# A change to a kernel

A Trainium2 kernel in raw Bass. Each change is traced through the code before it is run; then its result is given, and at the end why.

## The inputs

From the reference program:

~~~python
D_MODEL = 1024
BATCH = 1
SEQ = 256
DEPTH = 1
DEC_BATCH = 8
DEC_SEQ = 8
PAST_LEN = 1024
PAGE_SIZE = 128
HEAD_DIM = 64
N_FOX_HEADS = 8
N_MOBA_HEADS = 8
FOX_WIDTH = N_FOX_HEADS * HEAD_DIM
MOBA_WIDTH = N_MOBA_HEADS * HEAD_DIM
IN_WIDTH = 3 * FOX_WIDTH + N_FOX_HEADS + 3 * MOBA_WIDTH
FOX_QBLOCK = 128
MOBA_BLOCK = 256
MOBA_TOPK = 3
MOBA_QCHUNK = 16
T5_BUCKETS = 32
T5_MAX_DIST = 128
N_GROUPS = 4
EXPERTS_PER_GROUP = 8
N_EXPERTS = N_GROUPS * EXPERTS_PER_GROUP
TOPK_IN_GROUP = 2
D_EXPERT = D_MODEL // 4
MOE_ROW_BLOCK = 128
RMS_EPS = 1e-6
kernel_name = 'hymba_fox_moba_hmoe_decode_step'
~~~

The reference program's inputs, by name, type and shape:

~~~text
x_prompt: float32 [1, 256, 1024]
x_sample: float32 [8, 8, 1024]
cache_fox_k: float32 [1, 80, 128, 8, 64]
cache_fox_v: float32 [1, 80, 128, 8, 64]
cache_fox_logf: float32 [1, 80, 128, 8]
cache_moba_k: float32 [1, 80, 128, 8, 64]
cache_moba_v: float32 [1, 80, 128, 8, 64]
page_table: int32 [8, 8]
c_prompt: float32 [1, 1024]
c_sample: float32 [8, 1024]
w_ada: float32 [1, 1024, 6144]
b_ada: float32 [1, 6144]
g_attn: float32 [1, 1024]
w_in: float32 [1, 1024, 3080]
b_forget: float32 [1, 8]
g_out_fox: float32 [1, 512]
g_out_moba: float32 [1, 512]
t5_bias: float32 [32, 8]
w_out: float32 [1, 1024, 1024]
g_ffn: float32 [1, 1024]
w_router_group: float32 [1, 1024, 4]
b_router_group: float32 [1, 4]
w_router_expert: float32 [1, 1024, 32]
b_router_expert: float32 [1, 32]
w1: float32 [1, 32, 1024, 256]
w3: float32 [1, 32, 1024, 256]
w2: float32 [1, 32, 256, 1024]
g_final: float32 [1024]
~~~

## The kernel

This version passes the check below. Parts that the changes do not touch are left out, as marked.

~~~python
from contextlib import ExitStack
import numpy as np
import concourse.bass as bass
from concourse import mybir
F32 = mybir.dt.float32
I32 = mybir.dt.int32
U32 = mybir.dt.uint32
ALU = mybir.AluOpType
ACT = mybir.ActivationFunctionType
AX = mybir.AxisListType
P = 128
D = 1024
KC = D // P
NP = 256
NB = 8
NQ = 8
NS = NB * NQ
NT = NP + NS
TILES = [(0, P), (P, P), (2 * P, NS)]
H = 8
HD = 64
W = H * HD
# ... lines 23 to 25 left out
NSEQ = NB + 1
# ... lines 27 to 29 left out
NE = NG * EPG
DE = 256
FC = DE // P
BLK = 64
ASSIGN = 2 * NT
SORTED = ASSIGN + BLK
MAXOV = (ASSIGN - 1) // BLK
BUCKETS = 32
MOD_SHIFT1, MOD_SCALE1, MOD_GATE1, MOD_SHIFT2, MOD_SCALE2, MOD_GATE2 = range(6)
CONST = {}
_at = 0
for _n, _w in [("ident", P), ("ones", P), ("half0", P), ("half1", P), ("causal", 2 * P), ("before", P),
               ("block_id", 2), ("block_no", 4), ("iota32", NE), ("iota_ov", MAXOV),
               ("suf_lo", P), ("suf_same", P), ("suf_page", P), ("own_mask", NS), ("neg_prefix", NS)]:
    if _n == "suf_lo":
        NCONST = _at
# ... lines 46 to 48 left out
REV = 256
FWD = 144
WROW = 384 + NQ + FWD
# ... lines 52 to 84 left out
def trunk_kernel(nc, ins, outs):
    (x_prompt, x_sample, cache_fox_k, cache_fox_v, cache_fox_logf, cache_moba_k, cache_moba_v, page_table,
     c_prompt, c_sample, w_ada, b_ada, g_attn, w_in, b_forget, g_out_fox, g_out_moba, t5_bias, w_out, g_ffn,
     w_rg, b_rg, w_re, b_re, w1, w3, w2, g_final, consts, dist_onehot, seq_onehot) = ins
# ... lines 89 to 93 left out
    scr_y = nc.dram_tensor("scr_y", ((NE + MAXOV) * BLK, D), F32).ap()
    with ExitStack() as ctx:
# ... lines 96 to 99 left out
        RS = 3
        SLOT = 8 * D
        ES = 4
        ESLOT = 2 * KC * DE + FC * D
        ring = sb("ring", [P, RS * SLOT])
# ... lines 105 to 112 stand in the diff
        xh = sb("xh", [P, 2 * KC * NT])
        xT = xh[:, 0:KC * NT].rearrange("p (k t) -> p k t", k=KC)
        hT = xh[:, KC * NT:].rearrange("p (k t) -> p k t", k=KC)
        oT = hT
        cst = sb("cst", [P, NCONST])
        def const(name, rows=P):
            a, b = CONST[name]
            return cst[0:rows, a:b] if a < NCONST else early[0:rows, a - NCONST:b - NCONST]
        ident, ones = const("ident"), const("ones")
        modT = sb("modT", [P, 6 * KC, NSEQ])
        parT = sb("parT", [P, 72])
# ... lines 124 to 127 left out
        t5 = sb("t5", [BUCKETS, H])
        t5_far = sb("t5_far", [P, H])
        rstd = sb("rstd", [P, NT])
        lfT = sb("lfT", [H, NT])
        lft = sb("lft", [P, 3, H])
        table = sb("table", [1, NB * PAGES], I32)
        def region(a, n):
            return work[:, a:a + n]
# ... lines 136 to 142 left out
        pr_pt = region(13056, 2 * 384).rearrange("p (a n) -> p a n", a=2)
# ... lines 144 to 149 left out
        logf_tb = region(16896, 512)
        suffix = region(17408, 512)
# ... lines 152 to 160 stand in the diff
        h_sort = region(0, KC * SORTED).rearrange("p (k t) -> p k t", k=KC)
        h_tok = region(5632, 3 * D).rearrange("p (t d) -> p t d", t=3)
# ... lines 163 to 165 left out
        y_st = region(14336, 2 * D).rearrange("p (a d) -> p a d", a=2)
        h_cur = region(16384, 2 * KC * BLK).rearrange("p (a k t) -> p a k t", a=2, k=KC)
# ... lines 168 to 170 left out
        gfin = region(8704, D)
        y_a = region(0, 3 * D).rearrange("p (t d) -> p t d", t=3)
# ... lines 173 to 178 stand in the diff
        mx_b = sb("mx_b", [P, P])
# ... lines 180 to 221 left out
        ov_tab = rt[0:1, 234:252].rearrange("p (a n) -> p a n", a=2)
# ... lines 223 to 230 stand in the diff
        nov_i = sb("nov_i", [1, 1], I32)
        assert MAXOV == 9
        ps = [ctx.enter_context(nc.psum_tensor(f"ps{i}", [P, 512], F32)) for i in range(8)]
        ring_in = [sem(f"ring_in{i}") for i in range(RS)]
        ring_free = [sem(f"ring_free{i}") for i in range(RS)]
        exp_in = [sem(f"exp_in{i}") for i in range(ES)]
# ... lines 237 to 253 stand in the diff
            def __init__(self, c, turn=None):
# ... lines 255 to 266 left out
            def in_slot(self, more):
# ... lines 268 to 276 stand in the diff
                return qkT[:, d, :], ps[r % 4][:, 0:NT], HD ** -0.5 if d // 4 % 2 == 0 else 1.0
# ... lines 278 to 280 left out
        def tok_evac(r):
# ... lines 282 to 307 stand in the diff
                vd = slot[u.slot][:, 4096:].rearrange("p (q t n) -> p q t n", q=2, t=4)
# ... lines 309 to 322 left out
            sp.wait_ge(ring_free[1], 8)
# ... lines 324 to 331 stand in the diff
                    sp.wait_ge(ring_free[s], n)
                load_expert(e, e, None, exp_in[e])
# ... lines 334 to 341 stand in the diff
                    sp.wait_ge(exp_free[k], turn + 1)
                    load_expert_dyn(turn * ES + ES + k, k, exp_in[k])
            sp.wait_ge(S["tabs"], 1)
# ... lines 345 to 353 left out
        def _(pool):
# ... lines 355 to 409 left out
            pool.wait_ge(S["tabs"], 1)
            def block_columns(e, par, first):
                r = pool.value_load(start_i[0:1, bass.ds(e, 1)], min_val=0, max_val=ASSIGN)
# ... lines 413 to 432 stand in the diff
            with pool.If(nov > 0):
# ... lines 434 to 443 stand in the diff
                                        bass.IndirectOffsetOnAxis(posu[0:n, t:t + 1], 0)
                                        ).then_inc(S["gather_a"], 16)
                pool.indirect_dma_start(y_b3[t][0:n, :], None, scr_y,
                                        bass.IndirectOffsetOnAxis(posu[0:n, 3 + t:4 + t], 0)
# ... lines 448 to 457 stand in the diff
                at += n
            act.dma_start(x_tok[:, 0:2, :], x_prompt[0].rearrange("(t p) d -> p t d", p=P)).then_inc(x_in, 16)
            act.dma_start(x_tok[0:NS, 2, :], x_sample.rearrange("b i d -> (b i) d")).then_inc(x_in, 16)
# ... lines 461 to 466 left out
            act.dma_start(brow[:, NG:], b_re.partition_broadcast(P).rearrange("p o n -> p (o n)")
                          ).then_inc(small_in, 16)
            act.dma_start(bfg[:], b_forget.rearrange("o h -> h o")).then_inc(small_in, 16)
            act.dma_start(t5[:], t5_bias).then_inc(small_in, 16)
# ... lines 471 to 476 stand in the diff
                act.wait_ge(S["x_tp"], k + 1)
                nc.scalar.copy(xT[:, k, :], ps[k % 4][:, 0:NT]).then_inc(S["x_ev_a"], 1)
            for k in range(KC):
                act.wait_ge(*((S["x_ev_a"], k // 2 + 1) if k % 2 == 0 else (S["x_ev_v"], k // 2 + 1)))
# ... lines 481 to 488 stand in the diff
            act.wait_ge(S["fg_v"], 3)
            nc.scalar.activation(work[0:H, 16000:16000 + NT], work[0:H, 16000:16000 + NT], ACT.Ln
                                 ).then_inc(S["fg_a"], 1)
            for r in range(0, 22, 2):
                act.wait_ge(S["proj_mm"], r + 1)
                dst, src, scale = proj_evac(r)
# ... lines 495 to 519 left out
            act.dma_start(o_fl_p[0, 0].rearrange("(t p) h -> p t h", p=P), lft[:, 0:2, :]).then_inc(S["out_dma"], 16)
            act.dma_start(o_fl_s[0].rearrange("b i h -> (b i) h"), lft[0:NS, 2, :]).then_inc(S["out_dma"], 16)
            act.wait_ge(S["f_ready"], 2)
# ... lines 523 to 528 stand in the diff
            act.wait_ge(S["w_dma"], 16)
# ... lines 530 to 535 left out
            for t in range(4):
                act.dma_start(ft[96:128, 1, :, t, :], shifted(384 + NQ + P - 32 * t, 32, NQ)
                              ).then_inc(S["own_dma"], 16)
            for b in range(NB):
# ... lines 540 to 545 stand in the diff
                    a, b = (0, P) if j == 0 else (P, 3 * P)
                    last = nc.scalar.activation(pr_s[:, n % 2, a:b], pr_s[:, n % 2, a:b], ACT.Exp,
# ... lines 548 to 553 left out
                nc.scalar.activation(p_tile[:, u.par, :], p_tile[:, u.par, :], ACT.Exp).then_inc(S["p_exp"], 1)
# ... lines 555 to 585 left out
            for r in range(6):
                act.wait_ge(S["gt_mm"], r + 1)
                t, hf = r // 2, r % 2
                n = TILES[t][1]
                nc.scalar.copy(g_tok[0:n, t, 512 * hf:512 * hf + 512], ps[4 + r % 2][0:n, :]).then_inc(S["gt_ev"], 1)
            act.wait_ge(S["onehot"], 6)
# ... lines 592 to 624 stand in the diff
            act.wait_ge(S["fin_v"], 2)
            act.dma_start(y_prompt[0].rearrange("(t p) d -> p t d", p=P)[:, 0], x_tok2[:, 0, :]
                          ).then_inc(S["fin_out"], 16)
# ... lines 628 to 633 left out
        def _(v):
            chain = [0]
            def link(ins):
                chain[0] += 1
                ins.then_inc(S["vl"], 1)
                v.wait_ge(S["vl"], chain[0])
# ... lines 640 to 645 left out
            bias_rows = work[0:H, 17408:17408 + WROW]
            nc.vector.memset(bias_rows, NEG).then_inc(S["t5_ev"], 1)
            v.wait_ge(S["head_tp"], 2)
# ... lines 649 to 658 stand in the diff
            rms = [0]
            def inv_rms(dst, src, n):
                ts(dst, src, 1.0 / n, EPS, ALU.mult, ALU.add).then_inc(S["var_done"], 1)
                rms[0] += 1
                v.wait_ge(S["sqrt_done"], rms[0])
                link(nc.vector.reciprocal(dst, dst))
            def normed(dst, src):
                return tt(dst, src, rstd[:].unsqueeze(1).broadcast_to([P, KC, NT]), ALU.mult)
            def modulate(x, m_scale, m_shift, signal):
                sv = x[:, :, NP:].rearrange("p k (b i) -> p k b i", b=NB)
# ... lines 669 to 672 left out
                for k in range(KC):
# ... lines 674 to 693 stand in the diff
            ts(lfT[:], ps[4][0:H, 0:NT], bfg[:, 0:1], None, ALU.add).then_inc(S["fg_v"], 1)
            v.wait_ge(S["fg_v"], 1)
            stt(az, lfT[:], -1.0, lfT[:], ALU.mult, ALU.max).then_inc(S["fg_v"], 1)
            def proj_round(r):
                v.wait_ge(S["proj_mm"], r + 1)
                dst, src, scale = proj_evac(r)
# ... lines 700 to 707 left out
            nc.vector.tensor_tensor_scan(f_cum[:, 0:P], const("ones", H), lfT[:, 0:P], 0.0, ALU.mult, ALU.add
                                         ).then_inc(S["f_ready"], 1)
            v.wait_ge(S["f_ready"], 1)
# ... lines 711 to 716 stand in the diff
            nc.vector.tensor_copy(lft[:, 0:2, :], ps[6][:, 0:2 * H].rearrange("p (t h) -> p t h", t=2))
            nc.vector.tensor_copy(lft[0:NS, 2, :], ps[6][0:NS, 2 * H:3 * H]).then_inc(S["lf_ev"], 1)
# ... lines 719 to 723 left out
                nc.vector.tensor_copy(k_out[0:n, g, t, :], ps[4 + r % 2][0:n, :]).then_inc(S["ktok_ev"], 1)
# ... lines 725 to 741 left out
            nc.vector.tensor_copy(suffix.rearrange("p (c h t) -> p c t h", c=16, h=H),
                                  ps[5][:, :].rearrange("p (c t h) -> p c t h", c=16, t=4)
# ... lines 744 to 758 stand in the diff
            link(tt(fox_tab, const("causal").unsqueeze(1).broadcast_to([P, H, NP]), fox_tab, ALU.subtract))
            v.wait_ge(S["w_dma"], 32)
# ... lines 761 to 781 left out
                nc.vector.tensor_copy(oT[rows, n // 2, 0:NP], ps[4 + n % 2][rows, 0:NP]).then_inc(S["pr_out"], 1)
# ... lines 783 to 790 left out
            sv = s_tile.rearrange("p (q h t i) -> p q h t i", q=2, h=H, t=4)
# ... lines 792 to 797 left out
            def unit_scores(u, nxt, prev):
# ... lines 799 to 804 left out
                bank = ps[u.par]
# ... lines 806 to 812 left out
                    tt(s_tile, bank[:, :], far_tab, ALU.add).then_inc(S["s_added"], 1)
# ... lines 814 to 860 left out
                tt(p_half[:], p_tile[:, u.par, 0:256], p_tile[:, u.par, 256:512], ALU.add).then_inc(S["p_add"], 1)
# ... lines 862 to 893 left out
            for k in range(KC):
                v.wait_ge(S["wo_mm"], k + 1)
                bank = ps[2 + k % 4]
# ... lines 897 to 946 left out
                nc.vector.tensor_copy(dst, src).then_inc(S["v_moe"], 1)
# ... lines 948 to 987 left out
            nc.vector.tensor_copy(nov_i[:], ov_hi[:, NE - 1:NE]).then_inc(S["tabs"], 1)
            v.wait_ge(S["iota_done"], 1)
            for t, (_, n) in enumerate(TILES):
                ts(place1[0:n, t, :], iota_s[0:n, :], slots[0:n, 0, t:t + 1], None, ALU.is_equal
                   ).then_inc(S["onehot"], 1)
# ... lines 993 to 998 stand in the diff
                nc.vector.tensor_copy(h_sort[:, k, 512:ASSIGN], ps[2 * (k % 2) + 1][:, 0:ASSIGN - 512]
                                      ).then_inc(S["sort_v"], 1)
            v.wait_ge(S["g2_tp"], 1)
            nc.vector.tensor_copy(g2_row[:, 0:512], ps[6][0:NSEQ, :])
# ... lines 1003 to 1011 stand in the diff
                    st().then_inc(hid_sig, 1)
# ... lines 1013 to 1016 left out
                nc.vector.tensor_copy(y_st[0:BLK, par, 512:], ps[3 + 2 * par][0:BLK, :]).then_inc(S["y_ev_v"], 1)
# ... lines 1018 to 1034 left out
                    nc.vector.tensor_copy(y_st[0:BLK, 0, 512:], ps[3][0:BLK, :]).then_inc(S["y_ev_v"], 1)
# ... lines 1036 to 1039 left out
            for t, (_, n) in enumerate(TILES):
# ... lines 1041 to 1051 left out
                v.wait_ge(S["fin_v"], 2 * t + 1)
                stt(x, x, ss_f[0:n, t:t + 1], gfin[0:n, :], ALU.mult, ALU.mult).then_inc(S["fin_v"], 1)
# ... lines 1054 to 1068 stand in the diff
                    pe.wait_ge(S["x_ev_a" if k % 2 == 0 else "x_ev_v"], (k - 4) // 2 + 1)
                for t, (t0, n) in enumerate(TILES):
                    last = tp(ps[k % 4][:, t0:t0 + n], x_tok[0:n, t, k * P:(k + 1) * P], const("ident", n)[:, 0:n])
                last.then_inc(S["x_tp"], 1)
            def sum_squares(bank, src, chunks, sig, base, done, freed=None):
                for j, k in enumerate(chunks):
                    pe.wait_ge(sig, base + k + 1)
                    last = mm(ps[bank][:, 0:NT], ones, src[:, k, :], start=(j == 0), stop=(j == len(chunks) - 1))
# ... lines 1077 to 1106 stand in the diff
                for k in range(KC):
                    if transposed:
# ... lines 1109 to 1116 left out
                last.then_inc(S["proj_mm"], 1)
            pe.wait_ge(S["f_ready"], 2)
# ... lines 1119 to 1138 stand in the diff
                    rows = slice(64 * (h % 2), 64 * (h % 2) + 64)
                    last = mm(ps[2 * g + h % 2][0:NS, h // 2 * NS:(h // 2 + 1) * NS], qkT[rows, 8 * g + 4 + h // 2, NP:],
# ... lines 1141 to 1146 left out
            bank = ps[5][:, :].rearrange("p (c t h) -> p c t h", c=16, t=4)
            mm(ps[5][:, :], const("suf_lo"), logf_raw, start=True, stop=False)
            mm(ps[5][:, :], const("suf_same"), logf_tb, start=False, stop=False)
# ... lines 1150 to 1155 stand in the diff
                rows, c = head_rows(n)
# ... lines 1157 to 1170 left out
            def prompt_pv(n):
                rows, _ = head_rows(n)
# ... lines 1173 to 1179 stand in the diff
                mm(o[rows, 0:P], v_tok[:, n // H, 0, cols], pr_pt[:, n % 2, 0:P], start=True, stop=True)
# ... lines 1181 to 1218 left out
                mm(o, ones, p_tile[:, u.par, 512:576], start=False, stop=True).then_inc(S["lsum"], 1)
# ... lines 1220 to 1260 left out
            wv = slot[1].rearrange("p (k e) -> p k e", k=KC)
# ... lines 1262 to 1275 left out
            for r in range(12):
                src = (xT, hT)[r // 6]
                t, hf = r % 6 // 2, r % 2
# ... lines 1279 to 1314 left out
            for r in range(6):
                t, hf = r // 2, r % 2
                t0, n = TILES[t]
                if r >= 2:
                    pe.wait_ge(S["gt_ev"], r - 1)
                mm(ps[4 + r % 2][0:n, :], seq_oh[:, t0:t0 + n], g2_row[:, 512 * hf:512 * hf + 512],
# ... lines 1321 to 1337 stand in the diff
                last.then_inc(freed, 1)
            def step_hidden(e, k, turn):
                pe.wait_ge(exp_in[k], turn * 48 + 48)
                pe.wait_ge(S["hx"], e + 1)
                if not (isinstance(e, int) and e < 2):
# ... lines 1343 to 1362 stand in the diff
            nov = pe.value_load(nov_i[0:1, 0:1], min_val=0, max_val=MAXOV)
            with pe.If(nov > 0):
                with pe.Fori(0, nov) as i:
                    pe.wait_ge(S["ov_in"], i * 48 + 48)
# ... lines 1367 to 1372 stand in the diff
_INS = ['x_prompt', 'x_sample', 'cache_fox_k', 'cache_fox_v', 'cache_fox_logf', 'cache_moba_k', 'cache_moba_v',
# ... lines 1374 to 1392 left out
~~~

## The check

Each version is built for the chip and then run in the instruction-level simulator with its race detector on. The run must end, and the outputs must be finite and agree with the reference within bounds. A version can fail by a data race, a semaphore race, a deadlock, NaN or inf, wrong values, a read of memory that it has not written, or a refusal by the build. The simulator fills memory that was never written with NaN and refuses most reads of bytes that still belong to an earlier tile. The race detector takes semaphore waits and drains, with what follows from them, as order. Queue order serves between TensorE's matmuls and transposes, except in the row-tile case below; on another engine it does not order a compute instruction's write after an earlier compute instruction's read, whatever the distance. It also counts as data races, when nothing orders them, two engines on one PSUM bank and 32-partition quadrant, reads included; two matmuls from different row tiles of one tiling mode into one bank and quadrant; and two Pool instructions in which different Q7 cores both read or both write the same 16 partitions, the cores being counted from each operand's start partition. A wait on an engine's compute instruction covers its earlier compute instructions. Most reads of SBUF or PSUM bytes last written under another tensor's name are refused, padding included.

## Change 1, to the kernel above

~~~diff
--- before.py
+++ after.py
@@ -105,8 +105,7 @@
         slot = [ring[:, i * SLOT:(i + 1) * SLOT] for i in range(RS)]
         eplace = [0, 3, 1, 2]
         eslot = [ring[:, i * ESLOT:(i + 1) * ESLOT] for i in eplace]
-        w1_of = [s[:, 0:KC * DE].rearrange("p (k n) -> p k n", k=KC) for s in eslot]
-        w3_of = [s[:, KC * DE:2 * KC * DE].rearrange("p (k n) -> p k n", k=KC) for s in eslot]
+        w13_of = [s[:, 0:2 * KC * DE].rearrange("p (k n) -> p k n", k=KC) for s in eslot]
         w2_of = [s[:, 2 * KC * DE:].rearrange("p (k n) -> p k n", k=FC) for s in eslot]
         work = sb("work", [P, 19456])
         early = work[:, 13824:13824 + NEARLY]
@@ -152,9 +151,10 @@
         far_tab = region(17920, 512)
         own = region(18432, 1024).rearrange("p (g h t) -> p g h t", g=2, h=H)
         x_tok = region(10240, 3 * D).rearrange("p (t d) -> p t d", t=3)
+        ada_row = [work[0:NSEQ, 4096:4096 + D].rearrange("p (a n) -> p a n", a=2),
+                   xh[0:NSEQ, KC * NT:KC * NT + D].rearrange("p (a n) -> p a n", a=2)]
         c_row, c_sig = work[0:NSEQ, 0:D], work[0:NSEQ, D:2 * D]
         par_row = work[0:72, 2 * D:2 * D + P]
-        silu_cT = region(3600, KC * NSEQ).rearrange("p (k s) -> p k s", k=KC)
         dist_oh = work[0:BUCKETS, 3 * D:3 * D + REV + FWD]
         sq1 = region(0, KC * NT).rearrange("p (k t) -> p k t", k=KC)
         sq = region(14336, KC * NT).rearrange("p (k t) -> p k t", k=KC)
@@ -173,6 +173,7 @@
         y_b = region(3 * D, 2 * D + D // 2)
         y_b3 = [region(3072, D), region(4096, D), region(17408, D)]
         small = sb("small", [P, 640])
+        silu_cT = small[:, 560:560 + KC * NSEQ].rearrange("p (k s) -> p k s", k=KC)
         gt_sum = small[:, 0:128]
         eq4 = small[:, 128:384]
         mx_a = region(16064, 256)
@@ -223,8 +224,9 @@
         ov_a = work[0:1, 8704:8704 + 9 * 32].rearrange("p (j n) -> p j n", j=9)
         ov_b = work[0:1, 8704 + 288:8704 + 576].rearrange("p (j n) -> p j n", j=9)
         mr = [rstd[:], region(16896, NT)]
-        e_sig = region(18752, 4 * BLK).rearrange("p (a n) -> p a n", a=2)
-        hid = region(19008, 4 * BLK).rearrange("p (a n) -> p a n", a=2)
+        e_sig = work[0:BLK, 17408:17408 + 2 * DE].rearrange("p (a n) -> p a n", a=2)
+        hid = region(17408 + 2 * DE, 2 * DE).rearrange("p (a n) -> p a n", a=2)
+        hid_t = region(18752, 2 * FC * BLK).rearrange("p (a f t) -> p a f t", a=2, f=FC)
         ov_st = rt[0:1, 252:253]
         start_i = sb("start_i", [1, NE], I32)
         ov_i = sb("ov_i", [1, 2 * MAXOV], I32)
@@ -237,17 +239,16 @@
         exp_free = [sem(f"exp_free{i}") for i in range(ES)]
         table_in, cst_in, c_in, par_in, x_in, small_in = [sem(n) for n in (
             "table_in", "cst_in", "c_in", "par_in", "x_in", "small_in")]
-        names = """c_exp c_silu head_tp head_ev x_tp x_ev_a x_ev_v sq_done ssq_done var_done sqrt_done rs_done
-            mod_ev h_done fg_mm fg_v fg_a fg_done proj_mm proj_a proj_v ktok_tp ktok_ev kout_dma out_dma
-            lf_tp lf_ev f_ready f_dma t5_mm t5_ev w_dma tab_dma own_init own_dma ownm_done own_mm own_done
-            logf_in logf_pre suf_mm suf_done ftab_ready pr_smm pr_max pr_exp pr_norm pr_tp pr_pt pr_pv pr_out
-            qrep_a qrep_p qcur_init qcur scores kt_ready s_added gt_ready gate_mm max_part max_t diag max_bc
-            p_sub p_exp p_add lsum pv o_done own_cp vl vlc vlp hx
-            osq ossq on_done wo_mm wo_done sq2 ssq2 h2_done r_mm lg_ready sel_exp sel_rdy rank_mm tabs
-            onehot iota_done htok_tp htok_ev g2_tp g2_ev gt_mm gt_ev sort_mm sort_a sort_v
-            h_mm h_exp hid y_mm y_ev_a y_ev_v y_dma0 y_dma1 v_moe x2tok_done
-            ov_in ov_free ov_hx ov_h ov_exp ov_hid ov_y ov_ea ov_ev ov_dma v_ov gather_a gather_b gf_in
-            zero_set zero_dma fin_sq fin_sqrt fin_v fin_out seq_in pad_done r_a""".split()
+        names = """c_exp c_silu ada_half ada_mm ada_row mod_tp head_tp head_ev x_tp x_ev_a x_ev_v sq_done ssq_done
+            var_done sqrt_done mod_ev h_done fg_mm fg_v fg_a proj_mm proj_a proj_v ktok_tp ktok_ev out_dma
+            lf_tp lf_ev f_ready f_dma t5_mm t5_ev w_dma tab_dma own_init own_dma own_mm own_done logf_in
+            logf_pre suf_mm suf_done pr_smm pr_max pr_exp pr_norm pr_tp pr_pt pr_pv pr_out qrep_a qrep_p
+            qcur_init qcur scores kt_ready s_added gt_ready gate_mm max_part max_t diag max_bc p_sub p_exp
+            p_add lsum pv o_done vl vlc vlp hx osq ossq on_done wo_mm wo_done sq2 ssq2 h2_done r_mm
+            lg_ready sel_rdy rank_mm tabs onehot iota_done htok_tp htok_ev g2_tp g2_ev gt_mm gt_ev sort_mm
+            sort_a sort_v h_mm h_exp hid hid_tp hid_t y_mm y_ev_a y_ev_v y_dma0 y_dma1 v_moe ov_in ov_hx
+            ov_h ov_exp ov_hid ov_y gather_a gather_b gf_in zero_set zero_dma fin_sq fin_sqrt fin_v fin_out
+            seq_in pad_done r_a""".split()
         S = {n: sem(n) for n in names}
         block = ctx.enter_context(nc.Block())
         class Unit:
@@ -268,9 +269,9 @@
                 n = self.c // RS + more
                 return n if self.turn is None else self.turn * 2 + n
         NU = 2 * NB
-        PROJ = ([(True, 6, j * P, j) for j in range(8)]
-                + [(False, 7, 0, (0, t)) for t in range(3)] + [(True, 7, W + j * P, 8 + j) for j in range(4)]
-                + [(True, 8, j * P, 12 + j) for j in range(4)] + [(False, 8, W, (1, t)) for t in range(3)])
+        PROJ = ([(True, 2, j * P, j) for j in range(8)]
+                + [(False, 3, 0, (0, t)) for t in range(3)] + [(True, 3, W + j * P, 8 + j) for j in range(4)]
+                + [(True, 4, j * P, 12 + j) for j in range(4)] + [(False, 4, W, (1, t)) for t in range(3)])
         def proj_evac(r):
             transposed, _, _, d = PROJ[r]
             if transposed:
@@ -282,26 +283,37 @@
             t, hf = r % 6 // 2, r % 2
             n = TILES[t][1]
             return (x_tok2, h_tok)[r // 6][0:n, t, 512 * hf:512 * hf + 512], ps[4 + r % 4][0:n, :]
-        WLOADS = [3, 4, 3]
+        ADA_AT = [0, 1, 5, 6, 7, 8]
+        WIN_AT = {2: [(0, 1024)], 3: [(1024, 512), (1544, 512)], 4: [(2056, 1024)]}
+        WLOADS = [4, 3, 3]
         def unit_loads(u):
             n = 16 * (WLOADS[u.slot] + 2 * PAGES * (u.c // RS + 1))
             return n if u.turn is None else u.turn * (2 * 16 * 2 * PAGES) + n
+        def ada_full(r):
+            n = ADA_AT[r // 2]
+            return (S["ada_mm"], r // 2 + 1) if r % 2 == 0 else (ring_free[n % RS], n // RS + 1)
         @block.sync
         def _(sp):
+            sp.dma_start(c_row[0:1, :], c_prompt).then_inc(c_in, 16)
+            sp.dma_start(c_row[1:NSEQ, :], c_sample).then_inc(c_in, 16)
+            sp.dma_start(cst[:], consts[:, 0:NCONST]).then_inc(cst_in, 16)
             ada = w_ada[0].rearrange("(k p) e -> p k e", p=P)
-            for n in range(6):
+            win = w_in[0].rearrange("(k p) e -> p k e", p=P)
+            for n in range(9):
                 if n >= RS:
                     sp.wait_ge(ring_free[n % RS], n // RS)
-                sp.dma_start(slot[n % RS].rearrange("p (k e) -> p k e", k=KC),
-                             ada[:, :, n * D:(n + 1) * D]).then_inc(ring_in[n % RS], 16)
-            win = w_in[0].rearrange("(k p) e -> p k e", p=P)
-            for n, cols in ((6, [(0, 1024)]), (7, [(1024, 512), (1544, 512)]), (8, [(2056, 1024)])):
-                sp.wait_ge(ring_free[n % RS], n // RS)
-                at = 0
-                for c0, w in cols:
-                    sp.dma_start(slot[n % RS].rearrange("p (k e) -> p k e", k=KC)[:, :, at:at + w],
-                                 win[:, :, c0:c0 + w]).then_inc(ring_in[n % RS], 16)
-                    at += w
+                sv = slot[n % RS].rearrange("p (k e) -> p k e", k=KC)
+                if n in WIN_AT:
+                    at = 0
+                    for c0, w in WIN_AT[n]:
+                        sp.dma_start(sv[:, :, at:at + w], win[:, :, c0:c0 + w]).then_inc(ring_in[n % RS], 16)
+                        at += w
+                elif n == 0:
+                    sp.dma_start(sv[:, :, 0:512], ada[:, :, 0:512]).then_inc(S["ada_half"], 16)
+                    sp.dma_start(sv[:, :, 512:], ada[:, :, 512:D]).then_inc(ring_in[0], 16)
+                else:
+                    m = ADA_AT.index(n)
+                    sp.dma_start(sv, ada[:, :, m * D:(m + 1) * D]).then_inc(ring_in[n % RS], 16)
             sp.wait_ge(table_in, 16)
             def load_unit(u):
                 kd = slot[u.slot][:, 0:4096].rearrange("p (a n) -> p a n", a=PAGES)
@@ -324,8 +336,8 @@
             sp.dma_start(slot[1].rearrange("p (k e) -> p k e", k=KC),
                          w_out[0].rearrange("(k p) e -> p k e", p=P)).then_inc(ring_in[1], 16)
             def load_expert(e, k, s, inc):
-                sp.dma_start(w1_of[k], w1[0, e].rearrange("(k p) n -> p k n", p=P)).then_inc(inc, 16)
-                sp.dma_start(w3_of[k], w3[0, e].rearrange("(k p) n -> p k n", p=P)).then_inc(inc, 16)
+                sp.dma_start(w13_of[k][:, :, 0:DE], w1[0, e].rearrange("(k p) n -> p k n", p=P)).then_inc(inc, 16)
+                sp.dma_start(w13_of[k][:, :, DE:], w3[0, e].rearrange("(k p) n -> p k n", p=P)).then_inc(inc, 16)
                 sp.dma_start(w2_of[k], w2[0, e].rearrange("(k p) n -> p k n", p=P)).then_inc(inc, 16)
             for e, need in ((0, [(0, 9)]), (1, [(2, 8)]), (2, [(0, 9), (1, 9)]), (3, [(1, 9), (2, 8)])):
                 for s, n in need:
@@ -334,8 +346,8 @@
             def expert_at(w, e, pat):
                 return w[0, bass.ds(e, 1)].rearrange(pat, p=P)
             def load_expert_dyn(e, k, inc):
-                sp.dma_start(w1_of[k], expert_at(w1, e, "o (k p) n -> p (o k) n")).then_inc(inc, 16)
-                sp.dma_start(w3_of[k], expert_at(w3, e, "o (k p) n -> p (o k) n")).then_inc(inc, 16)
+                sp.dma_start(w13_of[k][:, :, 0:DE], expert_at(w1, e, "o (k p) n -> p (o k) n")).then_inc(inc, 16)
+                sp.dma_start(w13_of[k][:, :, DE:], expert_at(w3, e, "o (k p) n -> p (o k) n")).then_inc(inc, 16)
                 sp.dma_start(w2_of[k], expert_at(w2, e, "o (k p) n -> p (o k) n")).then_inc(inc, 16)
             with sp.Fori(0, NE // ES - 1) as turn:
                 for k in range(ES):
@@ -413,20 +425,11 @@
                 if not first:
                     pool.wait_ge(S["h_mm"], e - 1)
                 nc.gpsimd.tensor_copy(h_cur[:, par], h_sort[:, :, bass.ds(r, BLK)]).then_inc(S["hx"], 1)
-            def store_block(e, par):
-                pool.wait_ge(S["y_ev_a"], e + 1)
-                pool.wait_ge(S["y_ev_v"], e + 1)
-                pool.dma_start(scr_y[bass.ds(e * BLK, BLK), :], y_st[0:BLK, par, :]).then_inc(S[f"y_dma{par}"], 16)
             for e in range(4):
                 block_columns(e, e % 2, e < 2)
-                if e >= 1:
-                    store_block(e - 1, (e - 1) % 2)
             with pool.Fori(0, NE // ES - 1) as turn:
                 for k in range(ES):
-                    e = turn * ES + ES + k
-                    block_columns(e, k % 2, False)
-                    store_block(e - 1, (k - 1) % 2)
-            store_block(NE - 1, 1)
+                    block_columns(turn * ES + ES + k, k % 2, False)
             for par in range(2):
                 pool.wait_ge(S[f"y_dma{par}"], 16 * NE // 2)
             nov = pool.value_load(nov_i[0:1, 0:1], min_val=0, max_val=MAXOV)
@@ -434,10 +437,6 @@
                 with pool.Fori(0, nov) as i:
                     r = pool.value_load(ov_i[0:1, bass.ds(i, 1)], min_val=0, max_val=ASSIGN)
                     nc.gpsimd.tensor_copy(h_cur[:, 0], h_sort[:, :, bass.ds(r, BLK)]).then_inc(S["ov_hx"], 1)
-                    pool.wait_ge(S["y_ev_a"], i + NE + 1)
-                    pool.wait_ge(S["y_ev_v"], i + NE + 1)
-                    pool.dma_start(scr_y[bass.ds(i * BLK + NE * BLK, BLK), :], y_st[0:BLK, 0, :]
-                                   ).then_inc(S["y_dma0"], 16)
                     pool.wait_ge(S["y_dma0"], i * 16 + 16 * (NE // 2 + 1))
             for t, (_, n) in enumerate(TILES):
                 pool.indirect_dma_start(y_a[0:n, t, :], None, scr_y,
@@ -448,10 +447,6 @@
                                         ).then_inc(S["gather_b"], 16)
         @block.scalar
         def _(act):
-            act.dma_start(c_row[0:1, :], c_prompt).then_inc(c_in, 16)
-            act.dma_start(c_row[1:NSEQ, :], c_sample).then_inc(c_in, 16)
-            act.dma_start(cst[:], consts[:, 0:NCONST]).then_inc(cst_in, 16)
-            act.dma_start(early, consts[:, NCONST:]).then_inc(cst_in, 16)
             at = 0
             for v, n in ((b_ada, 48), (g_attn, 8), (g_ffn, 8), (g_out_fox, 4), (g_out_moba, 4)):
                 act.dma_start(par_row[at:at + n, :], v[0].rearrange("(a p) -> a p", p=P)).then_inc(par_in, 16)
@@ -471,6 +466,7 @@
             act.dma_start(t5_far[:], t5_bias[BUCKETS - 1:BUCKETS, :].partition_broadcast(P)
                           .rearrange("p o n -> p (o n)")).then_inc(small_in, 16)
             act.dma_start(dist_oh, dist_onehot).then_inc(small_in, 16)
+            act.dma_start(early, consts[:, NCONST:]).then_inc(small_in, 16)
             act.wait_ge(c_in, 32)
             nc.scalar.activation(c_sig, c_row, ACT.Exp, scale=-1.0).then_inc(S["c_exp"], 1)
             for k in range(0, KC, 2):
@@ -481,8 +477,14 @@
                 if k == 0:
                     act.wait_ge(S["head_ev"], 2)
                 nc.scalar.activation(sq1[:, k, :], xT[:, k, :], ACT.Square).then_inc(S["sq_done"], 1)
+            def ada_evac(r):
+                act.wait_ge(*ada_full(r))
+                nc.scalar.copy(ada_row[r // 4 > 0][:, r % 2, :], ps[6 + r % 2][0:NSEQ, :]).then_inc(S["ada_row"], 1)
+            ada_evac(0)
             act.wait_ge(S["var_done"], 1)
             nc.scalar.activation(rstd[:], rstd[:], ACT.Sqrt).then_inc(S["sqrt_done"], 1)
+            for r in range(1, 4):
+                ada_evac(r)
             act.wait_ge(S["fg_v"], 2)
             nc.scalar.activation(work[0:H, 16000:16000 + NT], work[0:H, 15500:15500 + NT], ACT.Exp, scale=-1.0
                                  ).then_inc(S["fg_a"], 1)
@@ -523,6 +525,8 @@
             act.dma_start(scr_f, work[0:H, 15500:15500 + NP]).then_inc(S["f_dma"], 16)
             act.wait_ge(S["t5_ev"], 3)
             act.dma_start(scr_w, work[0:H, 17408:17408 + WROW].unsqueeze(1).broadcast_to([H, P, WROW])).then_inc(S["w_dma"], 16)
+            for r in range(4, 8):
+                ada_evac(r)
             act.wait_ge(S["f_dma"], 16)
             act.wait_ge(S["out_dma"], 16 * 14)
             act.dma_start(fox_tab, scr_f.partition_broadcast(P)).then_inc(S["tab_dma"], 16)
@@ -540,6 +544,8 @@
                 act.dma_start(own[NQ * b:NQ * b + NQ, 1, :, NQ * b:NQ * b + NQ],
                               shifted(384 + NQ, NQ, NQ)
                               ).then_inc(S["own_dma"], 16)
+            for r in range(8, 12):
+                ada_evac(r)
             for n in range(16):
                 act.wait_ge(S["pr_max"], 3 * (n + 1))
                 for j in range(2):
@@ -592,33 +598,47 @@
             act.wait_ge(S["sort_mm"], KC)
             act.dma_start(gfin, g_final.rearrange("(o d) -> o d", o=1).partition_broadcast(P)
                           .rearrange("p o n -> p (o n)")).then_inc(S["gf_in"], 16)
-            def block_act(e, par, bank, ybank, smm, ssig, symm, syev, sdma, first):
-                act.wait_ge(smm, e + 1)
-                nc.scalar.activation(e_sig[:, par, :], ps[bank][:, 0:2 * BLK], ACT.Exp, scale=-1.0).then_inc(ssig, 1)
+            def block_exp(e, par, hidden_full, done):
+                act.wait_ge(hidden_full, e + 1)
+                nc.scalar.activation(e_sig[:, par, :], ps[par][0:BLK, 0:DE], ACT.Exp, scale=-1.0).then_inc(done, 1)
+            def block_turned(e, par):
+                act.wait_ge(S["hid_tp"], e + 1)
+                nc.scalar.copy(hid_t[:, par, :, :], ps[6][:, 0:FC * P].rearrange("p (f t) -> p f t", f=FC)[:, :, 0:BLK]
+                               ).then_inc(S["hid_t"], 1)
             def block_y_act(e, par, before):
                 act.wait_ge(S["y_mm"], e + 1)
                 if before is not None:
                     act.wait_ge(S[f"y_dma{par}"], before * 16)
                 nc.scalar.copy(y_st[0:BLK, par, 0:512], ps[2 + 2 * par][0:BLK, :]).then_inc(S["y_ev_a"], 1)
+            def store_block(e, par):
+                act.wait_ge(S["y_ev_a"], e + 1)
+                act.wait_ge(S["y_ev_v"], e + 1)
+                act.dma_start(scr_y[bass.ds(e * BLK, BLK), :], y_st[0:BLK, par, :]).then_inc(S[f"y_dma{par}"], 16)
             for e in range(4):
-                block_act(e, e % 2, e % 2, None, S["h_mm"], S["h_exp"], None, None, None, e < 2)
+                block_exp(e, e % 2, S["h_mm"], S["h_exp"])
                 if e >= 1:
                     block_y_act(e - 1, (e - 1) % 2, 1 if e == 3 else None)
+                block_turned(e, e % 2)
+                if e >= 1:
+                    store_block(e - 1, (e - 1) % 2)
             with act.Fori(0, NE // ES - 1) as turn:
                 for k in range(ES):
                     e = turn * ES + ES + k
-                    block_act(e, k % 2, k % 2, None, S["h_mm"], S["h_exp"], None, None, None, False)
+                    block_exp(e, k % 2, S["h_mm"], S["h_exp"])
                     block_y_act(e - 1, (k - 1) % 2, turn * 2 + (k + 3) // 2)
+                    block_turned(e, k % 2)
+                    store_block(e - 1, (k - 1) % 2)
             block_y_act(NE - 1, 1, NE // 2 - 1)
+            store_block(NE - 1, 1)
             nov = act.value_load(nov_i[0:1, 0:1], min_val=0, max_val=MAXOV)
             with act.If(nov > 0):
                 with act.Fori(0, nov) as i:
-                    act.wait_ge(S["ov_h"], i + 1)
-                    nc.scalar.activation(e_sig[:, 0, :], ps[0][:, 0:2 * BLK], ACT.Exp, scale=-1.0
-                                         ).then_inc(S["ov_exp"], 1)
+                    block_exp(i, 0, S["ov_h"], S["ov_exp"])
+                    block_turned(i + NE, 0)
+                    act.wait_ge(S["y_dma0"], i * 16 + 16 * (NE // 2))
                     act.wait_ge(S["ov_y"], i + 1)
-                    act.wait_ge(S["y_dma0"], i * 16 + 16 * (NE // 2))
                     nc.scalar.copy(y_st[0:BLK, 0, 0:512], ps[2][0:BLK, :]).then_inc(S["y_ev_a"], 1)
+                    store_block(i + NE, 0)
             for t, (_, n) in enumerate(TILES):
                 act.wait_ge(S["fin_sq"], 2 * t + 2)
                 nc.scalar.activation(ss_f[0:n, t:t + 1], ss_f[0:n, t:t + 1], ACT.Sqrt).then_inc(S["fin_sqrt"], 1)
@@ -649,10 +669,6 @@
             nc.vector.tensor_copy(silu_cT[:], ps[4][:, 0:KC * NSEQ].rearrange("p (k s) -> p k s", k=KC)
                                   ).then_inc(S["head_ev"], 1)
             nc.vector.tensor_copy(parT[:], ps[5][:, 0:72]).then_inc(S["head_ev"], 1)
-            v.wait_ge(S["t5_mm"], 1)
-            v.wait_ge(S["t5_ev"], 1)
-            nc.vector.tensor_copy(bias_rows[:, 0:REV], ps[7][0:H, 0:REV]).then_inc(S["t5_ev"], 1)
-            nc.vector.tensor_copy(bias_rows[:, 384 + NQ:], ps[7][0:H, REV:REV + FWD]).then_inc(S["t5_ev"], 1)
             for k in range(1, KC, 2):
                 v.wait_ge(S["x_tp"], k + 1)
                 nc.vector.tensor_copy(xT[:, k, :], ps[k % 4][:, 0:NT]).then_inc(S["x_ev_v"], 1)
@@ -674,20 +690,21 @@
                     ts(x[:, k, 0:NP], x[:, k, 0:NP], a[:, k, 0:1], s[:, k, 0:1], ALU.mult, ALU.add
                        ).then_inc(signal, 1)
             v.wait_ge(S["ssq_done"], 1)
-            inv_rms(rstd[:], ps[6][:, 0:NT], D)
+            inv_rms(rstd[:], ps[5][:, 0:NT], D)
             v.wait_ge(S["x_ev_a"], 4)
             link(normed(hT, xT))
-            with v.Fori(0, 2) as turn:
-                for k in range(RS):
-                    v.wait_ge(ring_free[k], turn + 1)
-                    tt(modT[:, bass.ds(turn * RS * KC + k * KC, KC), :],
-                       ps[k][:, 0:KC * NSEQ].rearrange("p (k s) -> p k s", k=KC),
-                       parT[:, bass.ds(turn * RS * KC + k * KC, KC)].unsqueeze(2).broadcast_to([P, KC, NSEQ]),
-                       ALU.add).then_inc(S["mod_ev"], 1)
-            v.wait_ge(S["mod_ev"], 6)
-            for m, at in ((MOD_SCALE1, 48), (MOD_SCALE2, 56)):
+            def mod_add(r):
+                v.wait_ge(S["mod_tp"], r + 1)
+                tt(modT[:, 4 * r:4 * r + 4, :],
+                   ps[4][:, 64 * (r % 2):64 * (r % 2) + 4 * NSEQ].rearrange("p (k s) -> p k s", k=4),
+                   parT[:, 4 * r:4 * r + 4].unsqueeze(2).broadcast_to([P, 4, NSEQ]), ALU.add).then_inc(S["mod_ev"], 1)
+            def mod_gain(m, at):
                 a = modT[:, m * KC:(m + 1) * KC, :]
                 link(stt(a, a, 1.0, parT[:, at:at + KC].unsqueeze(2).broadcast_to([P, KC, NSEQ]), ALU.add, ALU.mult))
+            for r in range(4):
+                mod_add(r)
+            v.wait_ge(S["mod_ev"], 4)
+            mod_gain(MOD_SCALE1, 48)
             modulate(hT, MOD_SCALE1, MOD_SHIFT1, S["h_done"])
             az, ez = work[0:H, 15500:15500 + NT], work[0:H, 16000:16000 + NT]
             v.wait_ge(S["fg_mm"], 1)
@@ -711,6 +728,10 @@
             nc.vector.tensor_tensor_scan(f_cum[:, P:NP], const("ones", H), lfT[:, P:NP], f_cum[:, P - 1:P],
                                          ALU.mult, ALU.add).then_inc(S["f_ready"], 1)
             nc.vector.memset(own, NEG).then_inc(S["own_init"], 1)
+            v.wait_ge(S["t5_mm"], 1)
+            v.wait_ge(S["t5_ev"], 1)
+            nc.vector.tensor_copy(bias_rows[:, 0:REV], ps[5][0:H, 0:REV]).then_inc(S["t5_ev"], 1)
+            nc.vector.tensor_copy(bias_rows[:, 384 + NQ:], ps[5][0:H, REV:REV + FWD]).then_inc(S["t5_ev"], 1)
             for r in range(5, 22, 2):
                 proj_round(r)
             v.wait_ge(S["lf_tp"], 1)
@@ -744,15 +765,21 @@
                                   ).then_inc(S["suf_done"], 1)
             v.wait_ge(S["own_mm"], 3)
             om = const("own_mask", NS).unsqueeze(1).broadcast_to([NS, H, NS])
-            link(tt(own[0:NS, 0], ps[7][0:NS, 0:H].unsqueeze(2).broadcast_to([NS, H, NS]), om, ALU.add))
+            link(tt(own[0:NS, 0], ps[0][0:NS, 256:256 + H].unsqueeze(2).broadcast_to([NS, H, NS]), om, ALU.add))
             def own_add(g):
                 for r in range(2):
                     o = own[0:NS, g, r::2, :]
                     last = tt(o, o, ps[2 * g + r][0:NS, 0:4 * NS].rearrange("p (h t) -> p h t", h=4), ALU.add)
                 last.then_inc(S["own_done"], 1)
             own_add(0)
+            for r in range(4, 8):
+                mod_add(r)
             v.wait_ge(S["own_dma"], 16 * (NB + 4))
             own_add(1)
+            for r in range(8, 12):
+                mod_add(r)
+            v.wait_ge(S["mod_ev"], 12)
+            mod_gain(MOD_SCALE2, 56)
             v.wait_ge(S["tab_dma"], 16)
             link(tt(fox_tab0, const("causal")[:, P:].unsqueeze(1).broadcast_to([P, H, P]), fox_tab[:, :, 0:P],
                     ALU.subtract))
@@ -993,6 +1020,7 @@
                 v.wait_ge(S["onehot"], 2 * t + 1)
                 stt(place1[0:n, t, :], iota_s[0:n, :], slots[0:n, 1, t:t + 1], place1[0:n, t, :], ALU.is_equal,
                     ALU.add).then_inc(S["onehot"], 1)
+            nc.vector.memset(hid[BLK:, :, :], 0.0)
             nc.vector.memset(h_sort[:, :, ASSIGN:], 0.0).then_inc(S["pad_done"], 1)
             for k in range(KC):
                 v.wait_ge(S["sort_mm"], k + 1)
@@ -1003,9 +1031,9 @@
             nc.vector.tensor_copy(g2_row[:, 512:], ps[7][0:NSEQ, :]).then_inc(S["g2_ev"], 1)
             def hidden(e, par, bank, exp_sig, hid_sig):
                 v.wait_ge(exp_sig, e + 1)
-                a, b, s = ps[bank][:, 0:2 * BLK], ps[bank][:, 2 * BLK:4 * BLK], e_sig[:, par, :]
+                a, b, s = ps[bank][0:BLK, 0:DE], ps[bank][0:BLK, DE:2 * DE], e_sig[:, par, :]
                 steps = [lambda: ts(s, s, 1.0, None, ALU.add), lambda: nc.vector.reciprocal(s, s),
-                         lambda: tt(s, s, a, ALU.mult), lambda: tt(hid[:, par, :], s, b, ALU.mult)]
+                         lambda: tt(s, s, a, ALU.mult), lambda: tt(hid[0:BLK, par, :], s, b, ALU.mult)]
                 for i, st in enumerate(steps):
                     if i:
                         v.wait_ge(hid_sig, e * 4 + i)
@@ -1054,15 +1082,13 @@
         @block.tensor
         def _(pe):
             mm, tp = nc.tensor.matmul, nc.tensor.transpose
-            pe.wait_ge(cst_in, 32)
+            pe.wait_ge(cst_in, 16)
             pe.wait_ge(S["c_silu"], 1)
             for k in range(KC):
                 last = tp(ps[4][:, k * NSEQ:(k + 1) * NSEQ], c_row[:, k * P:(k + 1) * P], const("ident", NSEQ)[:, 0:NSEQ])
             last.then_inc(S["head_tp"], 1)
             pe.wait_ge(par_in, 16 * 5)
             tp(ps[5][:, 0:72], par_row, const("ident", 72)[:, 0:72]).then_inc(S["head_tp"], 1)
-            pe.wait_ge(small_in, 16 * 9)
-            mm(ps[7][0:H, 0:REV + FWD], t5[:], dist_oh, start=True, stop=True).then_inc(S["t5_mm"], 1)
             pe.wait_ge(x_in, 32)
             for k in range(KC):
                 if k >= 4:
@@ -1077,30 +1103,45 @@
                     if j == 0 and freed is not None:
                         last.then_inc(freed, 1)
                 last.then_inc(done, 1)
-            sum_squares(6, sq1, range(KC), S["sq_done"], 0, S["ssq_done"])
+            def ada_mm(r):
+                m, hf = r // 2, r % 2
+                n = ADA_AT[m]
+                if r == 0:
+                    pe.wait_ge(S["ada_half"], 16)
+                else:
+                    pe.wait_ge(ring_in[n % RS], 16 * (1 if r < 4 else WLOADS[n % RS] - (n == 5)))
+                if r >= 2:
+                    pe.wait_ge(S["ada_row"], r - 1)
+                wv = slot[n % RS].rearrange("p (k e) -> p k e", k=KC)
+                for k in range(KC):
+                    last = mm(ps[6 + r % 2][0:NSEQ, :], silu_cT[:, k, :], wv[:, k, 512 * hf:512 * hf + 512],
+                              start=(k == 0), stop=(k == KC - 1))
+                last.then_inc(ada_full(r)[0], 1)
+            def ada_tp(r):
+                pe.wait_ge(S["ada_row"], r + 1)
+                if r >= 2:
+                    pe.wait_ge(S["mod_ev"], r - 1)
+                for c in range(4):
+                    last = tp(ps[4][:, 64 * (r % 2) + c * NSEQ:64 * (r % 2) + (c + 1) * NSEQ],
+                              ada_row[r // 4 > 0][:, r % 2, c * P:(c + 1) * P], const("ident", NSEQ)[:, 0:NSEQ])
+                last.then_inc(S["mod_tp"], 1)
             pe.wait_ge(S["head_ev"], 2)
-            pe.wait_ge(S["x_ev_a"], 4)
-            pe.wait_ge(S["x_ev_v"], 4)
-            for turn in range(2):
-                for s in range(RS):
-                    pe.wait_ge(ring_in[s], turn * 16 + 16)
-                    if turn > 0:
-                        pe.wait_ge(S["mod_ev"], turn * RS)
-                    wv = slot[s].rearrange("p (k e) -> p k e", k=KC)
-                    for m in range(KC):
-                        for k in range(KC):
-                            last = mm(ps[s][:, m * NSEQ:(m + 1) * NSEQ], wv[:, k, m * P:(m + 1) * P],
-                                      silu_cT[:, k, :], start=(k == 0), stop=(k == KC - 1))
-                    last.then_inc(ring_free[s], 1)
+            ada_mm(0)
+            sum_squares(5, sq1, range(KC), S["sq_done"], 0, S["ssq_done"])
+            for r in range(1, 4):
+                ada_mm(r)
+                ada_tp(r - 1)
+            ada_tp(3)
+            pe.wait_ge(S["mod_ev"], 4)
+            pe.wait_ge(small_in, 16 * 10)
+            mm(ps[5][0:H, 0:REV + FWD], t5[:], dist_oh, start=True, stop=True).then_inc(S["t5_mm"], 1)
             for k in range(KC):
                 pe.wait_ge(S["h_done"], k + 1)
                 last = mm(ps[4][0:H, 0:NT], wfg[:, k, :], hT[:, k, :], start=(k == 0), stop=(k == KC - 1))
             last.then_inc(S["fg_mm"], 1)
             for r, (transposed, item, col, d) in enumerate(PROJ):
                 if r in (0, 8, 15):
-                    pe.wait_ge(ring_in[item % RS], 16 * WLOADS[item % RS])
-                if r == 0:
-                    pe.wait_ge(S["mod_ev"], 6)
+                    pe.wait_ge(ring_in[item % RS], 16 * {2: 1, 3: 3, 4: 2}[item])
                 if r >= 4:
                     pe.wait_ge(S["proj_a" if r % 2 == 0 else "proj_v"], (r - 4) // 2 + 1)
                 wv = slot[item % RS].rearrange("p (k e) -> p k e", k=KC)
@@ -1119,20 +1160,22 @@
             for t, (t0, n) in enumerate(TILES):
                 last = tp(ps[6][0:n, t * H:(t + 1) * H], lfT[:, t0:t0 + n], const("ident", H)[:, 0:H])
                 if t == 0:
-                    last.then_inc(ring_free[8 % RS], 1)
+                    last.then_inc(ring_free[4 % RS], 1)
             last.then_inc(S["lf_tp"], 1)
             pe.wait_ge(S["proj_a"], 11)
             pe.wait_ge(S["proj_v"], 11)
             for r in range(6):
                 g, t = r // 3, r % 3
                 t0, n = TILES[t]
+                if r == 1:
+                    pe.wait_ge(S["t5_ev"], 3)
                 if r >= 2:
                     pe.wait_ge(S["ktok_ev"], r - 1)
                 for c in range(PC):
                     last = tp(ps[4 + r % 2][0:n, c * P:(c + 1) * P], qkT[:, 8 * g + 4 + c, t0:t0 + n], ident)
                 last.then_inc(S["ktok_tp"], 1)
             pe.wait_ge(S["lf_ev"], 1)
-            mm(ps[7][0:NS, 0:H], const("neg_prefix", NS), lft[0:NS, 2, :], start=True, stop=True
+            mm(ps[0][0:NS, 256:256 + H], const("neg_prefix", NS), lft[0:NS, 2, :], start=True, stop=True
                ).then_inc(S["own_mm"], 1)
             for g in range(2):
                 for h in range(H):
@@ -1150,6 +1193,11 @@
             mm(bank, const("suf_page"), tsum.unsqueeze(2).broadcast_to([P, 16, 4, H]), start=False, stop=False)
             mm(bank, ones, later.unsqueeze(2).broadcast_to([P, 16, 4, H]), start=False, stop=True
                ).then_inc(S["suf_mm"], 1)
+            for r in range(4, 12):
+                ada_mm(r)
+                if r > 4:
+                    ada_tp(r - 1)
+            ada_tp(11)
             def head_rows(n):
                 return slice(64 * (n % 2), 64 * (n % 2) + 64), 8 * (n // H) + n % H // 2
             def prompt_scores(n):
@@ -1173,7 +1221,9 @@
                 pe.wait_ge(S["pr_pt"], n + 1)
                 if n >= 2:
                     pe.wait_ge(S["pr_out"], n - 1)
-                elif n == 1:
+                elif n == 0:
+                    pe.wait_ge(S["mod_ev"], 12)
+                else:
                     pe.wait_ge(S["suf_done"], 1)
                 cols = slice(n % H * HD, (n % H + 1) * HD)
                 o = ps[4 + n % 2]
@@ -1321,17 +1371,18 @@
                    start=True, stop=True).then_inc(S["gt_mm"], 1)
             pe.wait_ge(S["gt_ev"], 6)
             def block_hidden(k, par, done):
-                for w, off in ((w1_of, 0), (w3_of, 2)):
-                    for f in range(FC):
-                        for c in range(KC):
-                            last = mm(ps[par][:, (off + f) * BLK:(off + f + 1) * BLK],
-                                      w[k][:, c, f * P:(f + 1) * P], h_cur[:, par, c, :],
-                                      start=(c == 0), stop=(c == KC - 1))
+                for c in range(KC):
+                    last = mm(ps[par][0:BLK, :], h_cur[:, par, c, :], w13_of[k][:, c, :],
+                              start=(c == 0), stop=(c == KC - 1))
                 last.then_inc(done, 1)
+            def block_turn(par):
+                for f in range(FC):
+                    last = tp(ps[6][:, f * P:(f + 1) * P], hid[:, par, f * P:(f + 1) * P], ident)
+                last.then_inc(S["hid_tp"], 1)
             def block_out(k, par, done, freed):
                 for hf in range(2):
                     for f in range(FC):
-                        last = mm(ps[2 + 2 * par + hf][0:BLK, :], hid[:, par, f * BLK:(f + 1) * BLK],
+                        last = mm(ps[2 + 2 * par + hf][0:BLK, :], hid_t[:, par, f, :],
                                   w2_of[k][:, f, 512 * hf:512 * hf + 512], start=(f == 0), stop=(f == FC - 1))
                     if hf == 0:
                         last.then_inc(done, 1)
@@ -1343,20 +1394,27 @@
                     pe.wait_ge(S["hid"], e * 4 - 4)
                 block_hidden(k, k % 2, S["h_mm"])
             def step_out(e, k):
-                pe.wait_ge(S["hid"], e * 4 + 4)
+                pe.wait_ge(S["hid_t"], e + 1)
                 if not (isinstance(e, int) and e < 2):
                     pe.wait_ge(S["y_ev_a"], e - 1)
                     pe.wait_ge(S["y_ev_v"], e - 1)
                 block_out(k, k % 2, S["y_mm"], exp_free[k])
+            def step_turn(e, k):
+                pe.wait_ge(S["hid"], e * 4 + 4)
+                if not (isinstance(e, int) and e < 1):
+                    pe.wait_ge(S["hid_t"], e)
+                block_turn(k % 2)
             for e in range(4):
                 step_hidden(e, e, 0)
                 if e >= 1:
                     step_out(e - 1, e - 1)
+                step_turn(e, e)
             with pe.Fori(0, NE // ES - 1) as turn:
                 for k in range(ES):
                     e = turn * ES + ES + k
                     step_hidden(e, k, turn + 1)
                     step_out(e - 1, (k - 1) % ES)
+                    step_turn(e, k)
             step_out(NE - 1, ES - 1)
             pe.wait_ge(S["y_ev_a"], NE)
             pe.wait_ge(S["y_ev_v"], NE)
@@ -1367,6 +1425,8 @@
                     pe.wait_ge(S["ov_hx"], i + 1)
                     block_hidden(0, 0, S["ov_h"])
                     pe.wait_ge(S["ov_hid"], i * 4 + 4)
+                    block_turn(0)
+                    pe.wait_ge(S["hid_t"], i + NE + 1)
                     pe.wait_ge(S["y_ev_a"], i + NE)
                     pe.wait_ge(S["y_ev_v"], i + NE)
                     block_out(0, 0, S["ov_y"], exp_free[0])
~~~

### Trace

1. Hunks in order.
- `w13_of` replaces `w1_of`/`w3_of`: [P, 8, 512] per expert slot.
- `ada_row` is new (`work` 4096:5120 and `xh` 2560:3584, 9 partitions); `silu_cT` moves to `small[:, 560:632]`.
- `e_sig` becomes `work[0:64, 17408:17920]`, `hid` 17920:18432, `hid_t` 18752:19008.
- New semaphores `ada_half`, `ada_mm`, `ada_row`, `mod_tp`, `hid_tp`, `hid_t`; unused names go.
- `PROJ` items become 2, 3, 4; `ADA_AT`, `WIN_AT`, `WLOADS = [4, 3, 3]`, `ada_full`.
- SP loads `c_row`, `cst` and nine ring items in a new order; expert loads fill halves of `w13_of`.
- `store_block` moves from Pool to ACT; `early` signals `small_in`.
- ACT gains `ada_evac` (ps[6], ps[7]), `block_exp`, `block_turned` (ps[6]).
- DVE: t5 copies move later and read ps[5]; `inv_rms` reads ps[5]; `mod_add` reads ps[4]; the own prefix reads ps[0]; memset of `hid[BLK:]`; `hidden` reshaped.
- PE: `ada_mm`, `ada_tp`, t5 matmul to ps[5], new waits, `block_hidden`, `block_turn`, `step_turn`.

2. Ring counts. Slot 0 holds items 0, 3, 6: `ring_in[0]` gets 1 + 2 + 1 = 4 DMAs (the first half of item 0 signals `ada_half`). Slot 1 holds 1, 4, 7: 3. Slot 2 holds 2, 5, 8: 3. This matches `WLOADS`. `ada_mm` waits: r=1 `ring_in[0]` 16; r=2,3 `ring_in[1]` 16; r=4,5 (n=5) 16·(3−1) = 32; r=6,7 64; r=8..11 48. `PROJ` waits 16, 48, 32 for items 2, 3, 4. Each value is the full count issued before SP's next `ring_free` wait, so no partial sum meets it. `ring_free` still totals 3 per slot: odd r increments once per ada item, item 4 at `ring_free[4 % RS]`; the increments for items 2 and 3 are left out.

3. `ada_full`. r=1 waits `ring_free[0] >= 1`, r=3 `ring_free[1] >= 1`, r=5 `ring_free[2] >= 2`, r=7 `ring_free[0] >= 3`, r=9 `ring_free[1] >= 3`, r=11 `ring_free[2] >= 3`. All increments come from PE in program order, and even r counts `ada_mm` 1 to 6. `cst_in` now has one DMA (16) and `small_in` ten (160); both PE waits are adjusted.

4. The first ada round on PE: `ada_mm(0)`, `sum_squares(5, ...)`, `ada_mm(1)`, `ada_tp(0)`, `ada_mm(2)`, `ada_tp(1)`, `ada_mm(3)`, `ada_tp(2)`, `ada_tp(3)`. Is ps[6 + r % 2] overwritten before evacuation? `pe.wait_ge(S["ada_row"], r - 1)` covers `ada_evac(r-2)`, which read that bank. Is `ada_row` overwritten before the transpose reads it? `ada_evac(2)` writes half 0 and waits `ada_mm >= 2`; `ada_mm(2)` follows `ada_tp(0)` on PE, and a wait on an engine's compute instruction covers its earlier compute instructions. `ada_evac(3)` is covered the same way against `ada_tp(1)`. `sum_squares` into ps[5] follows `pe.wait_ge(S["head_ev"], 2)`, which covers the `parT` copy out of ps[5].

5. ps[4] between `ada_tp` and `mod_add`. The write is `tp(ps[4][:, 64 * (r % 2) + c * NSEQ: ...])`: columns 0:36 for even r, 64:100 for odd r, all 128 partitions. The read is `ps[4][:, 64 * (r % 2):64 * (r % 2) + 4 * NSEQ]` after `v.wait_ge(S["mod_tp"], r + 1)`. `ps[4]` is [P, 512] fp32, 2 KiB per partition, so both halves lie in one bank and all four quadrants. Do the two engines overlap on it?
- r=0: PE writes 0:36, `mod_tp` = 1. DVE `mod_add(0)` may now read 0:36; `mod_ev` becomes 1 on its completion.
- r=1: `ada_tp(1)` waits `ada_row >= 2` only, since `if r >= 2` skips the `mod_ev` wait. `ada_row` = 2 comes from `ada_evac(1)`, which follows ACT's `var_done` wait and the Sqrt. `var_done` is incremented in `inv_rms`, before `mod_add(0)` in DVE's stream. `ada_mm(2)` in front waits `ring_in[1]` and `ada_row >= 1`. None of these follows `mod_add(0)`.
- In the other direction, `mod_add(0)` waits `mod_tp >= 1`, which covers `ada_tp(0)` and not `ada_tp(1)`.
- r=2: waits `mod_ev >= 1`, which covers `mod_add(0)`, but `mod_add(1)` on 64:100 is unordered with the write to 0:36.
- r=3: waits `mod_ev >= 2`; `mod_add(2)` is unordered. The same holds through r=11: `ada_tp(11)` waits `mod_ev >= 10`, leaving `mod_add(10)` open.

The Trainium skill, "PSUM — Partial Sum Buffer", states that a different address in the same bank and quadrant still collides, and that PSUM is to be guarded by bank and quadrant and not by address. The check counts such a pair as a data race. So `ada_tp(1)` against `mod_add(0)` is a data race, fixed by the semaphore graph and independent of timing.

6. Can execution stall before that point? DVE: `ssq_done`, `var_done`, `sqrt_done`, `normed`, `mod_add(0)`. ACT: squares, `ada_evac(0)` (needs `ada_mm(0)`, which needs `head_ev` 2 and `ada_half`), Sqrt, `ada_evac(1)` (needs `ada_mm(1)`, after `sum_squares`). No cycle forms, and both racing instructions run. `silu_cT` is written by DVE under `small` before `head_ev`; 560 + 72 = 632 ≤ 640. `ada_row[0]` at 4096:5120 lies above `dist_oh` (3072:3472) and `sq1` (0:2560).

7. t5 matmul into ps[5]: `pe.wait_ge(S["mod_ev"], 4)` covers DVE's earlier `inv_rms` read of ps[5]; the later transpose into ps[5] at r=1 waits `t5_ev >= 3`. The forget-gate matmul into ps[4] also follows `mod_ev` 4. Both close on those lines.

8. Second ada round. `ada_row[1]` overlays `hT`, last read by the projections on PE, which precede `ada_mm(4)`. `ada_mm(4)` writes ps[6] after `pe.wait_ge(S["lf_ev"], 1)`. `prompt_pv(0)` waits `mod_ev >= 12` before ps[4]. What orders `ada_tp(4)` after the last key-transpose evacuation of ps[4] lies in lines left out. The own prefix in ps[0] columns 256:264 is read after `own_mm >= 3`, which covers all three PE groups.

9. Expert loop. `block_hidden` writes [64, 512] fp32, one bank. `step_turn(e)` waits `hid >= 4e+4` and `hid_t >= e`, so ps[6] is free; `block_turned(e)` waits `hid_tp >= e+1`, which covers `step_out(e-1)` and so the last reader of `hid_t[par]`. Rows 64:128 of `hid` are zeroed by the memset, covered through later DVE increments. ACT's Exp on ps[par] precedes DVE's reads by `exp_sig`. `block_y_act(e-1)` at turn 0, k=0 waits `y_dma1 >= 16` (store 1), and the last waits 15·16; both stores were issued earlier on ACT after the `y_ev_a` and `y_ev_v` waits. `e_sig` overlaps `y_b3[2]` (17408:18432), whose gather follows Pool's `y_dma` waits. The order of the memset against earlier users of 17920:18432 depends on lines left out.

10. Weighing. Counts, shapes and the expert pipeline close on printed lines. The one fault shown in full is the shared bank ps[4]: PE's `ada_tp(1)` and DVE's `mod_add(0)` have no order between them, early in the kernel and on every schedule. The unresolved places come later. The forecast is a data race by PSUM bank conflict.

Verdict before the run: it fails with a data race (chance of passing: 4 in 100).

### Result

The version failed with a data race.

~~~text
PsumBankConflict: PSUM bank conflict (core 0): PE WRITE(ps4) and the earlier DVE READ(ps4) both use PSUM bank 4, partitions 0-31, and nothing orders them: the earlier instruction is DVE instruction #15 and engine PE is only synchronized with DVE instructions through #12.
Prior Instruction I-2886 : DVE TensorTensor wait:S[mod_tp]>=1 out=[dt.float32@modT_set:[[432, 128], [1, 36]]] in=[dt.float32@ps4_set:[[512, 128], [1, 36]], dt.float32@parT_set:[[72, 128], [1, 4], [0, 9]]] op=AluOpType.add  update:S[mod_ev]++1
Current Instruction I-4497 :  PE Matmult wait:S[ada_row]>=2 out=[dt.float32@ps4_set+64:[[512, 128], [1, 9]]] in=[dt.float32@cst_set:[[943, 9], [1, 9]], dt.float32@work_set+4608:[[19456, 9], [1, 128]]] start_tensor_calc=True stop_tensor_calc=True is_transpose=True tile_size=(32, 128) tile_position=(0, 0) 
~~~

## Trying a fix

Step 5 found this fault. I-4497 is `ada_tp(1)` (output `ps4_set+64`, wait `ada_row` 2) and I-2886 is `mod_add(0)` (wait `mod_tp` 1), DVE instruction #15; PE is synchronized only through #12. A repair must make every `ada_tp(r)` wait for `mod_add(r - 1)`.

~~~diff
--- before.py
+++ after.py
@@ -1120,6 +1120,6 @@
             def ada_tp(r):
                 pe.wait_ge(S["ada_row"], r + 1)
-                if r >= 2:
-                    pe.wait_ge(S["mod_ev"], r - 1)
+                if r >= 1:
+                    pe.wait_ge(S["mod_ev"], r)
                 for c in range(4):
                     last = tp(ps[4][:, 64 * (r % 2) + c * NSEQ:64 * (r % 2) + (c + 1) * NSEQ],
~~~

`mod_ev` reaches r when `mod_add(r - 1)` ends, and `mod_tp` orders the reverse direction, so bank 4 has one user at a time. No count changes. The tighter wait could deadlock, but `mod_add(7)` precedes the `own_dma` wait on DVE, and ACT issues those DMAs before `ada_evac(8)`, so no cycle is seen. The remaining risk is a later fault behind left-out lines: the memset of `hid`, other `small_in` waits, or bank 4 before `ada_tp(4)`. Chance of passing: 77 in 100.

The patched version passed the check.

The run confirms that the wait removes the conflict and adds no deadlock. It does not prove the lines left out, and the patched version was not run on a chip. The patch cures the fault and gives up the overlap of transpose r with `mod_add(r - 1)`. "A repair must make every `ada_tp(r)` wait" is too strong: separate banks could also serve, and `ada_tp(4)` already had its order. The forecast's risks were guesses at left-out lines.

## Why change 1 failed

The rule comes from the Trainium skill, "PSUM — Partial Sum Buffer": two engines on one bank and quadrant collide even at disjoint columns. The kernel before the change gave each round of a turn its own bank, `ps[s]`, and waited on `mod_ev` before reuse.

On a chip, harm needs the two to overlap in time (not run): that page reports status 1004 and mostly wrong data for the reader.

The trace in hindsight. The forecast was right, and step 5 decided it. One part of step 5 is false: the gap does not hold at every r through 11, because PE's `pe.wait_ge(S["mod_ev"], 4)` before the t5 matmul already orders `ada_tp(4)` after `mod_add(3)`. The same gap at r = 2, 3 and, on the printed lines, 5 to 11 was never reported, since the run stopped at r = 1; the repaired wait closes it. Steps 2, 8 and 9 rested on left-out lines: the `ring_free` increments for items 2 and 3, the order of `ada_tp(4)` after the last key evacuation of `ps[4]`, and the `hid` memset against earlier users of 17920:18432. The patched version keeps all three unchanged and passed, so the check found no fault in them; the lines that settle them are not printed, and nothing was run on a chip.

To carry over. When a change double-buffers a PSUM result by column offset, check whether both halves lie in one 2 KiB bank and quadrant. If they do, the PE write of round r must be ordered against the other engine's read of round r-1 as well, by a wait or by what follows from other waits; an order after the read of round r-2 alone is not enough. Halves in separate banks do not need that order.
